# A change to a kernel

A Trainium2 kernel in raw Bass. Each change is traced through the code before it is run; then its result is given, and at the end why.

## The inputs

From the reference program:

~~~python
D_MODEL = 1024
BATCH = 1
SEQ = 512
DEPTH = 4
N_MIXERS = 3
N_FOX_LAYERS = (DEPTH + 2) // 3
N_GLA_LAYERS = (DEPTH + 1) // 3
N_GDN_LAYERS = DEPTH // 3
RMS_EPS = 1e-6
FOX_HEADS = 8
FOX_HEAD_DIM = D_MODEL // FOX_HEADS
FOX_WIDTH = FOX_HEADS * FOX_HEAD_DIM
FOX_BLOCK = 128
FOX_FGATE_BIAS = 3.0
FOX_IN_DIM = 4 * FOX_WIDTH + FOX_HEADS
GLA_HEADS = 4
GLA_KEY_DIM = D_MODEL // 2 // GLA_HEADS
GLA_VAL_DIM = D_MODEL // GLA_HEADS
GLA_WIDTH = GLA_HEADS * GLA_VAL_DIM
GLA_RANK = 16
GLA_TAU = 16.0
GLA_CHUNK = 64
GLA_IN_DIM = 2 * GLA_HEADS * GLA_KEY_DIM + 2 * GLA_WIDTH + GLA_RANK
GDN_QK_HEADS = 4
GDN_V_HEADS = 8
GDN_HEAD_DIM = D_MODEL // GDN_V_HEADS
GDN_WIDTH = GDN_V_HEADS * GDN_HEAD_DIM
GDN_CONV = 4
GDN_CHUNK = 64
GDN_CONV_DIM = 2 * GDN_QK_HEADS * GDN_HEAD_DIM + GDN_WIDTH
GDN_IN_DIM = GDN_CONV_DIM + GDN_WIDTH + 2 * GDN_V_HEADS
DEPTH_2 = 2
CHUNK = 64
Q_BLOCK = 128
N_MIXERS_2 = 2
ATTN_HEADS = 8
ATTN_HEAD_DIM = 64
ROPE_DIM = ATTN_HEAD_DIM // 4
def setup_inputs(seed=0):
    out = dict(first_inputs(seed))
    for name, value in second_inputs(seed + 1).items():
        if name != "x":
            out[name + "_2"] = value
    return out
def setup_inputs(seed=0):
    import zlib
    import numpy as np
    out = dict(_drawn_inputs(seed))
    spreads = {}
    factors = {'fox_q_gain': 8.0,
     'fox_k_gain': 8.0,
     'gla_o_gain': 3.705,
     'gdn_o_gain': 5.068,
     'attn_lambda_q1_2': 171.264,
     'attn_lambda_q2_2': 8.0,
     'attn_lambda_k2_2': 8.0,
     'attn_subln_g_2': 126.862,
     'attn_lambda_k1_2': 8.0}
    for name, (base, spread) in spreads.items():
        noise = np.random.default_rng([zlib.crc32(name.encode()), seed]).standard_normal(out[name].shape)
        drawn = base * np.exp(spread * noise) if base else spread * noise
        out[name] = jnp.asarray(drawn.astype(out[name].dtype))
    for name, factor in factors.items():
        out[name] = (out[name] * factor).astype(out[name].dtype)
    return out
~~~

## The kernel

This version passes the check below. Parts that the changes do not touch are left out, as marked.

~~~python
from contextlib import ExitStack
import concourse.bass as bass
import numpy as np
from concourse import mybir
F32 = mybir.dt.float32
F32R = mybir.dt.float32r
BF16 = mybir.dt.bfloat16
ALU = mybir.AluOpType
ACT = mybir.ActivationFunctionType
AX = mybir.AxisListType.X
P = 128
SEQ = 512
D = 1024
# ... lines 14 to 22 left out
GDN_QK = 4
GDN_V = 8
ATTN_HEADS = 8
CHUNK = 64
# ... lines 27 to 51 left out
SCORE_BANKS = ((0, 1), (2, 3), (4, 7))
# ... lines 53 to 67 left out
        for tt in range(TT):
# ... lines 69 to 72 left out
def lane(tt, g):
    return 2 * (tt % 2) + g
def rotary_tables():
    half = 8
    inv = np.power(np.float32(500000.0), -np.arange(0, 2 * half, 2, dtype=np.float32) / np.float32(2 * half))
    angle = np.arange(SEQ, dtype=np.float32)[None, :] * inv[:, None].astype(np.float32)
    table = np.zeros((2, P, SEQ), np.float32)
    table[0] = 1.0
    for c in range(0, P, P // 2):
        for m, sign in enumerate((-1.0, 1.0)):
            table[0, c + half * m:c + half * m + half] = np.cos(angle)
            table[1, c + half * m:c + half * m + half] = sign * np.sin(angle)
    return table
# ... lines 86 to 93 stand in the diff
    at = dict(pair=0, full=0, filled=0, act=0, dve=0, gated=0, small=0, loads=0, rms=0, roots=0,
              squares=0, norms=0, added=0, ln=0, mixer={})
    def stage(kind, pairs=0, panels=0, full=0, filled=0, act=0, dve=0, gated=0,
              small=0, loads=0, rms=0, roots=0, squares=0, norms=0, added=0, ln=0, **more):
        st = dict(kind=kind, panels=panels, n_full=full, n_act=act, n_dve=dve, **{k: at[k] for k in at if k != "mixer"})
# ... lines 99 to 101 left out
        before = stages[-1] if stages else None
# ... lines 103 to 108 left out
        earlier = [s["norm"] for s in stages if "norm" in s]
# ... lines 110 to 132 left out
    def project(weights, layer, col, panels, rows, by, to, gated=0, sides=()):
# ... lines 134 to 176 left out
def six_mixer_stack(nc, t, out):
# ... lines 178 to 180 left out
    with ctx:
        base = -(-nc.sbuf_base // 64) * 64
        KB = 1024
        def sb(name, offset_kb, shape, dt=F32):
# ... lines 185 to 191 left out
        buf_a = sb("A", 96, [P, 8, SEQ])
# ... lines 193 to 209 left out
        ident = sb("identity", C0, [P, P])
        ones = sb("ones", C0 + .5, [P, P])
        tri = sb("triangle", C0 + 1, [P, P])
        chunk_tri = sb("chunk_triangle", C0 + 1.5, [P, P])
# ... lines 214 to 222 left out
        cols = sb("columns", C0 + 4.5, [P, 96])
# ... lines 224 to 250 left out
        key_rows = sb("key_rows", 64, [P, TT, GDN_QK * P])
        wq = [sb(f"w_and_queries_{m}", (80, 112)[m], [P, GDN_V, 4, CHUNK]) for m in range(2)]
        k_dec = [heads(f"keys_decayed_{m}", 88 + 4 * m) for m in range(2)]
        qk_dec = [heads(f"scores_decayed_{m}", 120 + 4 * m) for m in range(2)]
        solve_tiles = [[heads(f"{n}_{parity}", at + 4 * m) for m, n in enumerate(
            ("cross_blocks", "inverse_transposed", "solve_1", "solve_2", "solve_3", "solve_4"))]
            for parity, at in enumerate((16, 160))]
        delta_state = heads("delta_state", 184)
# ... lines 259 to 265 stand in the diff
        out_squares = sb("gdn_out_squares", 199.25, [P, P])
        selector = sb("row_selector", 192, [P, 16, P])
        gated_conv = sb("gated_convolution", 198, [P, SEQ])
        q_t = sb("queries", 160, [P, FOX_HEADS, SEQ])
        k_t = sb("keys", 176, [P, FOX_HEADS, SEQ])
# ... lines 271 to 286 left out
        bank = [ctx.enter_context(nc.psum_tensor(f"bank{n}", [P, SEQ], F32)) for n in range(8)]
        def sem(name):
            return ctx.enter_context(nc.semaphore(name))
# ... lines 290 to 317 left out
        small_split = sem("small_weights_split")
        small_full = sem("small_logits_full")
        squares_done = sem("squares_done")
        squares_used = sem("squares_used")
        root_in = sem("root_wanted")
        root_out = sem("root_done")
        rows_r = sem("norm_rows_done")
        fox = {n: sem("fox_" + n) for n in (
            "consts", "logits", "log", "cum_rows", "cum_split", "squares", "sums", "rows", "rows_turned", "q_taken", "k_taken",
            "v_taken", "z_taken", "silu", "scores", "exps", "normed", "max", "turned", "turned_used", "out_full",
            "out_taken")}
        diff = {n: sem("attn_" + n) for n in (
            "lam_in", "lam_out", "copied", "rotated", "v_taken", "scores", "max", "exps", "mixed", "turned", "turned_used", "weighed",
            "out_taken", "squares", "sums", "logs", "roots", "normed", "rows", "rows_turned")}
        fox_rsqrt = sem("fox_head_norms_done")
        gla = {n: sem("gla_" + n) for n in (
            "low_rows", "gates", "abs", "log", "sums", "decays", "keys", "keys_turned", "keys_rows",
            "inner_full", "inner", "out_full", "out_taken", "update", "state", "z_taken", "spread")}
        gdn = {n: sem("gdn_" + n) for n in (
            "silu", "rows", "turned", "logits", "logs", "g", "sums", "columns", "exps", "factors", "spread", "qk_ready", "keys_full",
            "keys_rows", "z_taken", "values_full", "values_rows", "selector", "out_squares", "out_means", "out_roots", "out_normed", "out_turned")}
# ... lines 339 to 344 stand in the diff
            for name, steps in (("act", ACT_STEPS), ("dve", DVE_STEPS)):
                if n in steps and name in also:
                    eng.wait_ge(solve[name][lane(tt, g)], len(steps) * (tt // 2) + steps.index(n) + 1)
        def small_columns(name, layer, c0, n):
# ... lines 349 to 393 left out
        def wait_bank(eng, st, j, b):
            if b < 3:
                eng.wait_ge(bank_full, st["full"] + 3 * j + b + 1)
            else:
                eng.wait_ge(w_used[1], st["pair"] + j + 1)
        block = ctx.enter_context(nc.Block())
        @block.sync
        def _(sp):
            for tt in range(TT):
                sp.dma_start(x[:, tt], t["x"][0, tt * P:tt * P + P]).then_inc(x_loaded[tt], 16)
            def load_slot(pair, odd, parts):
                if not (isinstance(pair, int) and pair == 0):
                    sp.wait_ge(w_split, 8 * pair - 4 + 4 * odd)
                for dst, src in parts:
                    sp.dma_start(raw[:, odd][dst], src).then_inc(w_loaded[odd], 16)
# ... lines 409 to 470 left out
        def _(pool):
            pool.memset(ident[:], 0.0).then_inc(pool_step, 1)
# ... lines 473 to 482 left out
            pool.affine_select(out=mask2_b[0:CHUNK], in_=mask2_b[0:CHUNK], compare_op=ALU.is_ge, fill=NEG,
                               base=CHUNK - 1, pattern=[[-1, P]], channel_multiplier=0).then_inc(consts, 1)
# ... lines 485 to 487 left out
            pool.tensor_copy(ident_b[:], ident[:]).then_inc(consts, 1)
            pool.memset(pick[:, 15:16], 1.0).then_inc(consts, 1)
            pool.tensor_copy(chunk_tri[:], tri[:]).then_inc(pool_step, 1)
            pool.wait_ge(pool_step, 6)
            pool.memset(chunk_tri[0:CHUNK, CHUNK:], 0.0).then_inc(consts, 1)
# ... lines 493 to 503 left out
        def _(pe):
# ... lines 505 to 544 left out
            def panel(pair, four, hi, lo, rows, wait_set, begin=dict, between=None, after_ln=False, turned=0):
                halves = 2 if between else 1
# ... lines 547 to 652 left out
            def turn_rows(nth, src, tt, by_pair=False):
                pe.wait_ge(rows_ready, TT * nth + tt + 1)
                for g in range(2):
                    for k in range(4):
                        kt = 4 * g + k
                        dst = bank[2 * tt + g][:, k * P:k * P + P]
                        if by_pair:
                            at = (kt % 2) * 2 * P + (tt % 2) * P
                            dst = bank[4 * (tt // 2) + kt // 2][:, at:at + P]
                        ins = pe.transpose(dst, src[:, tt, kt * P:kt * P + P], ident[:])
                    ins.then_inc(fill_full, 1)
            def small_logits(st, dst):
                pe.wait_ge(small_split, st["small"])
# ... lines 666 to 691 left out
            def spread(st, n, counter, freed, n_rows, dst, norm=0):
                if n >= 4:
                    pe.wait_ge(gated_raw, st["gated"] + freed(n))
                pe.matmul(dst[:], selector[0:n_rows, n], scratch(st, norm)["reciprocals"][0:n_rows], start=True, stop=True).then_inc(counter, 1)
# ... lines 696 to 702 left out
            for st in stages:
# ... lines 704 to 711 left out
                if kind == "join":
# ... lines 713 to 792 left out
                    by_pair = st["norm"] in ("ln1", "ln2") and not st["last"]
# ... lines 794 to 800 left out
                if kind == "fox":
# ... lines 802 to 844 left out
                    def scores(n):
# ... lines 846 to 848 left out
                        dst, keys = bank[2 + n % 3], (i + 1) * P
# ... lines 850 to 903 left out
                if kind == "attn":
                    def head_block(p, pos, odd):
# ... lines 906 to 913 left out
                        dst = bank[pos] if p == 2 else bank[(4, 7)[pos % 2]]
                        piece(st["pair"] + p, HEAD_ORDER[pos], odd, dst, False)
                    def pair_scores(n):
# ... lines 917 to 924 left out
                        keys = (i + 1) * P
# ... lines 926 to 979 left out
                if kind == "gla":
# ... lines 981 to 989 left out
                    pe.wait_ge(gla["keys"], GLA_HEADS)
# ... lines 991 to 1053 left out
                if kind == "gdn":
# ... lines 1055 to 1076 left out
                    def turn_values(n):
# ... lines 1078 to 1080 left out
                        for i in range(4):
                            ins = pe.transpose(bank[4 + g][:, i * P:i * P + P],
                                               buf_b[:, 4 * g + i, tt * P:tt * P + P], ident[:])
# ... lines 1084 to 1088 left out
                    for tt in range(TT):
                        if tt >= 2:
                            pe.wait_ge(gdn["keys_rows"], tt - 1)
                        for h in range(GDN_QK):
                            ins = pe.transpose(bank[6 + tt % 2][:, h * P:h * P + P],
                                               buf_a[:, GDN_QK + h, tt * P:tt * P + P], ident[:])
                        ins.then_inc(gdn["keys_full"], 1)
                        turn_values(4 + tt)
                    pe.wait_ge(gdn["factors"], 1)
                    def build(tt, g):
                        if tt >= 2:
                            solved(pe, g, tt - 2, LAST_STEP)
                        at = slice(tt * P, tt * P + P)
                        for i in range(4):
                            ins = pe.matmul(bank[lane(tt, g)][:, i * P:i * P + P], selector[0:GDN_V, 4 * g + i],
# ... lines 1104 to 1128 stand in the diff
                        if n == 1:
                            pe.wait_ge(solve["prepared"][lane(tt, g)], 5 * (tt // 2) + 3)
                            step(tt, g, n, x1, None, True)
                        if n == 2:
                            after(1)
                            step(tt, g, n, x2, x1)
                        if n == 3:
                            step(tt, g, n, x1, x2)
                        if n == 4:
                            after(2)
                            step(tt, g, n, x3, inverse)
# ... lines 1140 to 1159 left out
                        if n == 12:
                            after(10, 11)
                            step(tt, g, n, x1, x4)
                        if n == 13:
                            step(tt, g, n, inverse, None, True)
                        if n == 14:
                            after(12)
                            step(tt, g, n, x3, x2)
                        if n == 15:
                            after(13, 14)
                            step(tt, g, n, x4, x2)
# ... lines 1171 to 1177 stand in the diff
                        tt, half = c // 2, c % 2
                        solved(pe, g, tt, 16)
                        if c == 0:
                            pe.wait_ge(gdn["selector"], 1)
                        else:
                            pe.wait_ge(recur["state"][g], c)
                        pe.wait_ge(solve["prepared"][lane(tt, g)], 5 * (tt // 2) + 4)
# ... lines 1185 to 1191 left out
                    def write_state(c, g):
                        tt, rows = c // 2, slice(CHUNK * (c % 2), CHUNK * (c % 2) + CHUNK)
                        pe.wait_ge(recur["v_new"][g], c + 1)
                        if c < 2 * TT - 1:
                            for i in range(4):
                                ins = pe.matmul(bank[6 + g][:, i * P:i * P + P], k_dec[tt % 2][rows, 4 * g + i],
                                                v_new[rows, 4 * g + i], start=True, stop=True)
# ... lines 1199 to 1205 stand in the diff
                        if turn == 0:
                            build(tt, g)
                        if turn == 1:
                            products(tt, g)
# ... lines 1210 to 1217 left out
        def _(act):
            steps = [0]
            def link(ins):
                steps[0] += 1
                ins.then_inc(act_step, 1)
                act.wait_ge(act_step, steps[0])
            def load_norm(norm, which, last):
                vectors = [(norm_w, "norm_w")] if norm == "rms" else [(norm_w, norm + "_g_2"), (norm_b, norm + "_b_2")]
                for dst, name in vectors:
                    act.dma_start(dst[:], across(t[name][which])).then_inc(rows_loaded, 16)
# ... lines 1228 to 1232 left out
            def load_vectors(st):
                if st["gated"]:
                    act.wait_ge(gated_low, st["gated"])
                for dst, src in prep_loads(st):
                    with nc.allow_non_contiguous_dma(reason="a few kilobytes of small vectors"):
                        act.dma_start(dst, src).then_inc(mixer_loaded, 16)
            def weights_high(pair, odd):
# ... lines 1240 to 1243 left out
                act.activation(w_hi[:, odd], raw[:, odd], ACT.Copy).then_inc(w_high, 1)
            def high(st, h):
# ... lines 1246 to 1249 left out
                act.activation(g_hi[:, h], gated_tile(st, h)[:], ACT.Copy).then_inc(gated_high, 1)
# ... lines 1251 to 1258 left out
            def square_tiles(st, tiles, base=0, norm=0):
                squares = scratch(st, norm)["squares"]
                for k, src in enumerate(tiles):
# ... lines 1262 to 1266 left out
                    act.activation(o, src, ACT.Square).then_inc(squares_done, 1)
            def behind(st, n):
                if st["to"] == "gate G":
                    high(st, n)
                else:
                    act.wait_ge(dve_freed, st["dve"] + n + 1)
                    dst = buf_a[:, n] if n < 8 else buf_b[:, n - 8]
                    act.activation(dst, dst, ACT.Silu).then_inc(gdn["silu"], 1)
            def side(st, name):
# ... lines 1276 to 1284 left out
                if name == "gdn turned":
                    act.wait_ge(gdn["logits"], 1)
                    link(act.activation(small[:, 1], small[:, 1], ACT.Exp, scale=-1.0))
                    act.activation(small[:, 1], small[:, 1], ACT.Ln, bias=1.0).then_inc(gdn["logs"], 1)
                    act.activation(vec[:, 0:32], vec[:, 0:32], ACT.Exp).then_inc(gdn["logs"], 1)
                    act.activation(small[:, 5], small[:, 5], ACT.Sigmoid).then_inc(gdn["logs"], 1)
                if name == "gdn sums":
                    act.wait_ge(gdn["columns"], 1)
                    act.activation(small[:, 4], small[:, 2], ACT.Exp).then_inc(gdn["exps"], 1)
                    act.activation(small[:, 3], small[:, 3], ACT.Exp).then_inc(gdn["exps"], 1)
# ... lines 1295 to 1297 left out
            for st in stages:
# ... lines 1299 to 1393 left out
                if kind == "project":
                    func, name = (ACT.Silu if "silu" in st["to"] else ACT.Copy), st["to"].split()[-1]
                    dst = {"A": buf_a, "B": buf_b, "C": buf_c, "D": buf_d}.get(name)
# ... lines 1397 to 1412 left out
                if kind == "ffn_up":
                    def up(j, four, first=False):
                        weights_high(st["pair"] + j + 1, 0)
                        for m in range(2):
                            full = (bank_full, st["full"] + 3 * j + m + 1)
                            wait_all(act, full, *([] if first else [(dve_freed, st["dve"] + 2 * j + m - 1)]))
                            act.activation(gate_act[:, m], bank[4 * four + m][:], ACT.Silu).then_inc(act_freed, 1)
                        weights_high(st["pair"] + j + 1, 1)
                        for m in range(2):
# ... lines 1422 to 1424 left out
                            act.activation(o, hidden[:, m], ACT.Copy).then_inc(h_high, 1)
# ... lines 1426 to 1429 left out
                if kind == "fox":
# ... lines 1431 to 1443 left out
                    def exponentials(n):
# ... lines 1445 to 1448 left out
                        keys = (i + 1) * P
# ... lines 1450 to 1460 left out
                    def take_out(h):
                        act.wait_ge(fox["out_full"], 8 * nth + h + 1)
                        act.activation(q_t[:, h], bank[7][:], ACT.Copy).then_inc(fox["out_taken"], 1)
                    def behind_chunk(c, odd):
                        p, b = 4 + c // 4, c % 4
                        if not FOX_ROWS[p] and odd:
                            z = 4 * (p // 7) + b
                            wait_bank(act, st, p, b)
                            act.activation(buf_d[:, z], bank[c % 2][:], ACT.Copy).then_inc(fox["z_taken"], 1)
# ... lines 1470 to 1513 left out
                if kind == "attn":
# ... lines 1515 to 1520 left out
                    def take_head(p, pos):
# ... lines 1522 to 1525 left out
                        src = bank[pos] if p == 2 else bank[(4, 7)[pos % 2]]
                        act.activation(rotary_in[:], src[:], ACT.Copy).then_inc(diff["copied"], 1)
                    def pair_exponentials(n):
                        i = n % TT
                        keys = (i + 1) * P
                        for c in range(2):
# ... lines 1532 to 1535 left out
                            src = bank[SCORE_BANKS[score_slot(n)][c]]
# ... lines 1537 to 1539 left out
                    def take_pair(n):
                        keys = (n % TT + 1) * P
# ... lines 1542 to 1546 left out
                    def take_out(h):
                        act.wait_ge(diff["weighed"], TT * h + TT)
                        act.activation(buf_d[:, h], bank[5][:], ACT.Copy).then_inc(diff["out_taken"], 1)
# ... lines 1550 to 1593 left out
                if kind == "gla":
# ... lines 1595 to 1599 left out
                    for tt in range(TT):
                        act.wait_ge(gla["keys_turned"], tt + 1)
                        if tt == 0:
                            act.wait_ge(gla["keys"], GLA_HEADS)
                        act.activation(k_rows[:, tt], bank[4 + tt % 2][:], ACT.Copy).then_inc(gla["keys_rows"], 1)
# ... lines 1605 to 1631 left out
                if kind == "gdn":
# ... lines 1633 to 1638 left out
                    square_tiles(st, [buf_a[:, n] for n in range(2)])
                    take_gate(2)
                    weights_high(st["pair"] + 1, 0)
                    square_tiles(st, [buf_a[:, n] for n in range(2, 8)], base=2)
                    weights_high(st["pair"] + 1, 1)
                    inverse_root(st, 0, 8)
                    for n in range(3, 7):
                        take_gate(n)
                    take_gate(7)
                    for tt in range(TT):
                        act.wait_ge(gdn["keys_full"], tt + 1)
# ... lines 1650 to 1676 stand in the diff
                        act.wait_ge(recur["out_full"][g], c + 1)
                        act.activation(u_rows[rows, tt, 4 * g:4 * g + 4],
                                       bank[4 + g][OTHER[c % 2]].rearrange("p (a n) -> p a n", n=P), ACT.Copy)\
                            .then_inc(recur["out_free"][g], 1)
# ... lines 1681 to 1692 left out
                    for tt, g, turn in staggered():
# ... lines 1694 to 1701 left out
                        if (tt, g) == (2, 1) and turn in (TURNS, TURNS + 2):
                            for early in range(2):
                                act.wait_ge(solve["full"][lane(2, early)], 2 * n_full)
# ... lines 1705 to 1716 left out
        def _(dve):
            steps = [0]
            def link(ins):
                steps[0] += 1
                ins.then_inc(dve_step, 1)
                dve.wait_ge(dve_step, steps[0])
            def low(st, h):
                dve.wait_ge(gated_high, st["gated"] + h + 1)
                dve.tensor_tensor(g_lo[:, h], gated_tile(st, h)[:], g_hi[:, h].bitcast(F32), ALU.subtract).then_inc(gated_low, 1)
# ... lines 1726 to 1734 left out
            def norm_rows(st, src, n_rows, count, eps, norm=0, base=0, n_squares=16):
                dve.wait_ge(squares_used, st["squares"] + base + n_squares)
                u, y, t = [scratch(st, norm)[n][0:n_rows] for n in ("mean_squares", "reciprocals", "newton")]
                dve.tensor_scalar(u, src[0:n_rows], 1.0 / count, eps, ALU.mult, ALU.add).then_inc(root_in, 1)
# ... lines 1739 to 1749 left out
            def prep(st):
                dve.wait_ge(mixer_loaded, 16 * st["loads"])
                n = {"fox": FOX_HEADS, "gla": GLA_RANK, "gdn": 2 * GDN_V}.get(st["layer_kind"])
                if n:
                    link(dve.memset(s_pair[:].bitcast(F32), 0.0))
                    link(dve.tensor_copy(s_pair[:, :, 0:n], s_raw[:, :, 0:n]))
                    dve.tensor_tensor(s_pair[:, :, 32:32 + n], s_raw[:, :, 0:n], s_pair[:, :, 0:n].bitcast(F32),
                                      ALU.subtract).then_inc(small_split, 1)
# ... lines 1758 to 1772 left out
            def side(st, name, four):
                last = bank[4 * four + 3]
                if name.endswith("logits"):
                    n = {"gla": GLA_RANK, "gdn": 2 * GDN_V}[name.split()[0]]
                    dve.wait_ge(small_full, st["small"])
# ... lines 1778 to 1797 left out
                    dve.tensor_tensor_scan(x_, resets[:], a_, 0.0, ALU.mult, ALU.add).then_inc(gla["sums"], 1)
# ... lines 1799 to 1821 left out
            for st in stages:
                kind, nth = st["kind"], st["nth"]
                if kind in ("fill", "join"):
# ... lines 1825 to 1865 left out
                    def transposed_low(tt):
                        if st["last"]:
                            return
                        for n in (2 * tt, 2 * tt + 1):
# ... lines 1870 to 1872 left out
                            dve.tensor_tensor(xt_lo[at], bank[n][:].rearrange("p (k n) -> p k n", k=4),
                                              xt_hi[at].bitcast(F32), ALU.subtract).then_inc(dve_freed, 1)
                    def add(tt):
                        if kind == "fill":
                            return
                        for j in range(2):
                            if 2 * tt + j < 7:
                                dve.wait_ge(bank_full, st["full"] + 2 * tt + j + 1)
# ... lines 1881 to 1960 left out
                if kind == "project":
                    to = st["to"]
                    for j in range(st["panels"]):
                        if j < len(st.get("sides", ())) and st["sides"][j]:
                            side(st, st["sides"][j], j % 2)
                        for b in range(4 if st.get("by", "dve") == "dve" else 0):
                            wait_bank(dve, st, j, b)
                            src = bank[4 * (j % 2) + b]
                            n = 4 * j + b
                            if to in ("A", "B", "C"):
                                dst = {"A": buf_a, "B": buf_b, "C": buf_c}[to]
                                o = c_rows[:, b, COLS * j:COLS * j + COLS] if st["rows"] else dst[:, n]
                                dve.tensor_copy(o, src[:]).then_inc(dve_freed, 1)
# ... lines 1974 to 1984 left out
                            if to == "gated conv":
# ... lines 1986 to 1988 left out
                                dve.tensor_tensor(buf_a[:, n], buf_a[:, n], src[:], ALU.mult).then_inc(dve_freed, 1)
                                dve.wait_ge(dve_freed, st["dve"] + n + 1)
                                taps(buf_b[:, n], buf_a[:, n], [cols[:, 8 * k + n:8 * k + n + 1] for k in range(3)])
                            if to == "gate G":
# ... lines 1993 to 1995 left out
                                dve.tensor_tensor(gated_conv[:], buf_b[:, n], src[:], ALU.mult).then_inc(dve_freed, 1)
                    if to == "gate G":
                        low(st, KT - 1)
                if kind == "ffn_up":
                    def up(j, four, first=False):
                        for m in range(2):
                            if m == 0:
                                dve.wait_ge(bank_full, st["full"] + 3 * j + 3)
# ... lines 2004 to 2010 left out
                        for m in range(2):
# ... lines 2012 to 2015 left out
                            dve.tensor_tensor(o, hidden[:, m], hi.bitcast(F32), ALU.subtract).then_inc(h_low, 1)
# ... lines 2017 to 2020 left out
                if kind == "fox":
# ... lines 2022 to 2048 left out
                    def forget_sums():
                        logits = bank[7]
                        dve.wait_ge(small_full, st["small"])
# ... lines 2052 to 2066 left out
                        dve.tensor_tensor(cum_split[32:32 + FOX_HEADS], cum_rows[0:FOX_HEADS],
                                          cum_split[0:FOX_HEADS].bitcast(F32), ALU.subtract).then_inc(fox["cum_split"], 1)
# ... lines 2069 to 2119 left out
                if kind == "attn":
# ... lines 2121 to 2125 left out
                    def pair_max(n):
                        for c in range(2):
# ... lines 2128 to 2133 left out
                            src = bank[SCORE_BANKS[score_slot(n)][c]]
# ... lines 2135 to 2145 left out
                    def rotate(p, pos):
                        c, h = 4 * (p - 2) + pos, 2 * (p - 2) + pos // 2
                        dst, scale = (buf_b[:, h], 1.0) if pos % 2 else (buf_a[:, h], 64 ** -.5)
# ... lines 2149 to 2153 left out
                        dve.tensor_tensor(dst, dst, rotary_sin[:], ALU.add).then_inc(diff["rotated"], 1)
# ... lines 2155 to 2197 left out
                    for h in range(ATTN_HEADS):
# ... lines 2199 to 2201 left out
                        dve.scalar_tensor_tensor(g_lo[:, h], bank[6 + h % 2][:], cols[:, 1:2], g_hi[:, h].bitcast(F32),
                                                 ALU.mult, ALU.subtract).then_inc(gated_low, 1)
                if kind == "gla":
                    dve.wait_ge(w_used[1], st["pair"])
                    for h in range(GLA_HEADS):
# ... lines 2207 to 2212 left out
                        dve.tensor_tensor(o, k, d_[:, :, CHUNK - 1:CHUNK].to_broadcast([P, 8, CHUNK]), ALU.mult)\
                            .then_inc(gla["keys"], 1)
                    def mask(tt):
# ... lines 2216 to 2220 left out
                    for c in range(7):
# ... lines 2222 to 2226 left out
                        for g in range(2):
                            dve.wait_ge(gla["update"], 2 * c + g + 1)
                            for h in (2 * g, 2 * g + 1):
                                o = slice(h * 256, h * 256 + 256)
                                src = bank[6 + g][:, (h % 2) * 256:(h % 2) * 256 + 256]
# ... lines 2232 to 2256 left out
                if kind == "gdn":
                    def wide(ap, n=P):
                        return ap.unsqueeze(2).to_broadcast([P, ap.shape[1], n])
                    def four_of(b):
                        return bank[b][:].rearrange("p (a n) -> p a n", n=P)
# ... lines 2262 to 2265 left out
                    for n in range(8):
                        dve.wait_ge(gdn["spread"], n + 1)
                        dve.scalar_tensor_tensor(buf_a[:, n], buf_a[:, n], float(P) ** -.5 if n < GDN_QK else 1.0,
                                                 bank[4 + n % 2][:], ALU.mult, ALU.mult).then_inc(gdn["qk_ready"], 1)
                    for n in range(2 * TT):
                        tt, g = divmod(n, 2)
                        dve.wait_ge(gdn["values_full"], n + 1)
                        dve.tensor_tensor(u_rows[:, tt, 4 * g:4 * g + 4], four_of(4 + g),
                                          wide(small[:, 5, tt * GDN_V + 4 * g:tt * GDN_V + 4 * g + 4]), ALU.mult)\
                            .then_inc(gdn["values_rows"], 1)
                    dve.wait_ge(gdn["keys_rows"], TT)
# ... lines 2277 to 2310 stand in the diff
                                .then_inc(solve["prepared"][lane(tt, g)], 1)
                        if turn == 4:
                            keys = key_rows[:, tt, 2 * g * P:(2 * g + 2) * P].rearrange("p (a n) -> p a n", n=P)
                            link(dve.tensor_tensor(by_pair(k_dec[m][:, four]), paired(keys),
                                                   by_pair(wide(small[:, 3, at])), ALU.mult))
                            dve.wait_ge(solve["decays"][lane(tt, g)], 3 * u + 2)
                            link(dve.tensor_copy(chunk_decay[:, tt, four], x3[:, four, CHUNK - 1::CHUNK]))
# ... lines 2318 to 2334 stand in the diff
                            o = other = inverse[:, four]
                        if n == 17:
                            ins = dve.tensor_copy(u_rows[:, tt, four], src)
                        else:
                            ins = dve.tensor_tensor(o, other, src, ALU.add)
                        ins.then_inc(solve["dve"][lane(tt, g)], 1)
                        if n == 14:
                            at = slice(tt * GDN_V + 4 * g, tt * GDN_V + 4 * g + 4)
                            keys = key_rows[:, tt, 2 * g * P:(2 * g + 2) * P].rearrange("p (a n) -> p a n", n=P)
                            dve.tensor_tensor(by_pair(x3[:, four]), paired(keys), by_pair(wide(small[:, 4, at])), ALU.mult)\
                                .then_inc(solve["prepared"][lane(tt, g)], 1)
                    def new_values(c, g):
# ... lines 2347 to 2350 left out
                        dve.tensor_tensor(v_new[rows, four], u_rows[rows, tt, four], four_of(4 + g)[rows], ALU.subtract)\
                            .then_inc(recur["v_new"][g], 1)
# ... lines 2353 to 2369 left out
                    def out_normalise(tt, h0, n):
                        o, at = u_rows[:, tt, h0:h0 + n], tt * GDN_V + h0
                        dve.tensor_tensor(o, o, wide(out_norms[:, 1, at:at + n]), ALU.mult).then_inc(gdn["out_normed"], 1)
# ... lines 2373 to 2440 left out
~~~

## The check

Each version is built for the chip and then run in the instruction-level simulator with its race detector on. The run must end, and the outputs must be finite and agree with the reference within bounds. A version can fail by a data race, a semaphore race, a deadlock, NaN or inf, wrong values, a read of memory that it has not written, or a refusal by the build. The simulator fills memory that was never written with NaN and refuses most reads of bytes that still belong to an earlier tile. The race detector takes semaphore waits and drains, with what follows from them, as order. Queue order serves between TensorE's matmuls and transposes, except in the row-tile case below; on another engine it does not order a compute instruction's write after an earlier compute instruction's read, whatever the distance. It also counts as data races, when nothing orders them, two engines on one PSUM bank and 32-partition quadrant, reads included; two matmuls from different row tiles of one tiling mode into one bank and quadrant; and two Pool instructions in which different Q7 cores both read or both write the same 16 partitions, the cores being counted from each operand's start partition. A wait on an engine's compute instruction covers its earlier compute instructions. Most reads of SBUF or PSUM bytes last written under another tensor's name are refused, padding included.

## Change 1, to the kernel above

~~~diff
--- before.py
+++ after.py
@@ -86,8 +86,9 @@
 def block_masks():
     row, col = np.arange(P)[:, None], np.arange(P)[None, :]
     same = row // CHUNK == col // CHUNK
-    block = row // 16 == col // 16
-    return np.stack([block & (col < row), same & ~block & (col < row), same]).astype(np.float32)
+    r, c = row % CHUNK, np.arange(CHUNK)[None, :]
+    block = r // 16 == c // 16
+    return np.stack([np.hstack([block & (c < r), r <= c]), np.hstack([~block & (c < r), r == c]), same]).astype(np.float32)
 PREP_LOADS = {"fox": 4, "gla": 4, "gdn": 9, "attn": 7, "conv": 3}
 def plan(layers):
     stages = []
@@ -259,7 +260,9 @@
         v_new = heads("values_new", 188)
         u_rows = buf_c[:].rearrange("p (t c) (a n) -> p t (c a) n", t=TT, n=P)
         masks = sb("block_masks", 196, [P, 3, P])
-        in_block, across_blocks, same_chunk = masks[:, 0], masks[:, 1], masks[:, 2]
+        in_block, across_blocks, same_chunk = masks[:, 0, 0:CHUNK], masks[:, 1, 0:CHUNK], masks[:, 2]
+        own_tri, own_identity = masks[:, 0, CHUNK:], masks[:, 1, CHUNK:]
+        halves = [slice(CHUNK * c, CHUNK * c + CHUNK) for c in range(2)]
         small = sb("gate_columns", 197.5, [P, 8, 32])
         chunk_decay = sb("chunk_decay", 198.5, [P, TT, GDN_V, 2])
         out_norms = sb("gdn_out_norms", 198.75, [P, 4, 32])
@@ -339,6 +342,10 @@
         solve = {n: [sem(f"gdn_{n}_{q}") for q in range(4)] for n in (
             "full", "prepared", "decays", "act", "dve")}
         n_full = 2 + LAST_STEP
+        def own_chunk(parity):
+            return [v[:, :, 0:CHUNK] for v in solve_tiles[parity]]
+        def four_own(q):
+            return bank[q][:, 0:4 * CHUNK].rearrange("p (a n) -> p a n", n=CHUNK)
         recur = {n: [sem(f"gdn_{n}_{g}") for g in range(2)] for n in (
             "ws", "v_new", "update", "state", "out_full", "out_free")}
         def solved(eng, g, tt, n, also=("act", "dve")):
@@ -1104,25 +1111,30 @@
                                             cum_rows[0:GDN_V, at], start=True, stop=True)
                         ins.then_inc(solve["full"][lane(tt, g)], 1)
                     def products(tt, g):
-                        at = slice(tt * P, tt * P + P)
                         pe.wait_ge(solve["decays"][lane(tt, g)], 3 * (tt // 2) + 2)
-                        for i in range(2):
-                            k = buf_a[:, GDN_QK + 2 * g + i, at]
-                            pe.matmul(bank[lane(tt, g)][:, i * P:i * P + P], k, k, start=True, stop=True)
-                        for i in range(2):
-                            ins = pe.matmul(bank[lane(tt, g)][:, (2 + i) * P:(3 + i) * P], buf_a[:, GDN_QK + 2 * g + i, at],
-                                            buf_a[:, 2 * g + i, at], start=True, stop=True)
+                        for m in range(2):
+                            for i in range(2):
+                                for c in range(2):
+                                    at = slice(tt * P + CHUNK * c, tt * P + CHUNK * c + CHUNK)
+                                    right = buf_a[:, (0 if m else GDN_QK) + 2 * g + i, at]
+                                    ins = pe.matmul(bank[lane(tt, g)][halves[c], (2 * m + i) * CHUNK:(2 * m + i + 1) * CHUNK],
+                                                    buf_a[:, GDN_QK + 2 * g + i, at], right, start=True, stop=True)
                         ins.then_inc(solve["full"][lane(tt, g)], 1)
                     def step(tt, g, n, left, right, flip=False):
                         if n > 1:
                             solved(pe, g, tt, n - 1)
                         for i in range(4):
-                            h, o = 4 * g + i, bank[lane(tt, g)][:, i * P:i * P + P]
-                            ins = pe.transpose(o, left[:, h], ident[:]) if flip else \
-                                pe.matmul(o, left[:, h], right[:, h], start=True, stop=True)
+                            for c, rows in enumerate(halves):
+                                h, o = 4 * g + i, four_own(lane(tt, g))[rows, i]
+                                if n == 16:
+                                    o = bank[lane(tt, g)][:, i * P + CHUNK * c:i * P + CHUNK * c + CHUNK]
+                                if n == 17:
+                                    o = bank[lane(tt, g)][rows, i * P:i * P + P]
+                                ins = pe.matmul(o, left[rows, h], own_identity[rows] if flip else right[rows, h],
+                                                start=True, stop=True)
                         ins.then_inc(solve["full"][lane(tt, g)], 1)
                     def solve_step(tt, g, n):
-                        cross, inverse, x1, x2, x3, x4 = solve_tiles[tt % 2]
+                        cross, inverse, x1, x2, x3, x4 = own_chunk(tt % 2)
                         def after(*earlier):
                             for e in earlier:
                                 solved(pe, g, tt, e)
@@ -1171,7 +1183,7 @@
                         if n == 16:
                             after(15)
                             pe.wait_ge(solve["prepared"][lane(tt, g)], 5 * (tt // 2) + 5)
-                            step(tt, g, n, x3, x1)
+                            step(tt, g, n, solve_tiles[tt % 2][4], x1)
                         if n == 17:
                             step(tt, g, n, x1, u_rows[:, tt])
                     def read_state(c, g):
@@ -1199,7 +1211,7 @@
                             ins.then_inc(recur["update"][g], 1)
                         for i in range(4):
                             ins = pe.matmul(bank[4 + g][OTHER[c % 2], i * P:i * P + P],
-                                            qk_dec[tt % 2][rows, 4 * g + i, rows], v_new[rows, 4 * g + i], start=False,
+                                            qk_dec[tt % 2][rows, 4 * g + i, 0:CHUNK], v_new[rows, 4 * g + i], start=False,
                                             stop=i == 3, skip_group_check=True)
                         ins.then_inc(recur["out_full"][g], 1)
                     for tt, g, turn in staggered():
@@ -1650,27 +1662,28 @@
                         act.activation(key_rows[:, tt], bank[6 + tt % 2][:], ACT.Copy).then_inc(gdn["keys_rows"], 1)
                     def decays(tt, g):
                         s, four, u = solve["decays"][lane(tt, g)], slice(4 * g, 4 * g + 4), tt // 2
-                        cross, inverse, x1, x2, x3, x4 = solve_tiles[tt % 2]
+                        cross, inverse, x1, x2, _, x4 = own_chunk(tt % 2)
+                        x3 = solve_tiles[tt % 2][4]
                         act.wait_ge(solve["prepared"][lane(tt, g)], 5 * u + 1)
                         act.activation(x2[:, four], x2[:, four], ACT.Exp, scale=-1.0).then_inc(s, 1)
                         act.activation(x3[:, four], bank[lane(tt, g)][:].rearrange("p (a n) -> p a n", n=P), ACT.Exp)\
                             .then_inc(s, 1)
                         act.wait_ge(solve["prepared"][lane(tt, g)], 5 * u + 2)
-                        o = qk_dec[tt % 2][:, four]
+                        o = qk_dec[tt % 2][:, four, 0:CHUNK]
                         act.activation(o, o, ACT.Exp).then_inc(s, 1)
                     def take_step(tt, g, n):
                         four = slice(4 * g, 4 * g + 4)
                         act.wait_ge(solve["full"][lane(tt, g)], n_full * (tt // 2) + 2 + n)
                         if n == 2:
                             act.wait_ge(solve["prepared"][lane(tt, g)], 5 * (tt // 2) + 4)
-                        cross, inverse, x1, x2, x3, x4 = solve_tiles[tt % 2]
+                        cross, inverse, x1, x2, x3, x4 = own_chunk(tt % 2)
                         dst = {1: x2, 2: x3, 3: x4, 5: x1, 6: x2, 8: x3, 10: x4, 11: x1, 12: x3, 13: x4, 15: x1}
                         if n == 16:
                             act.activation(wq[tt % 2][:, four, 0::3],
                                            bank[lane(tt, g)][:].rearrange("p (a c n) -> p a c n", c=2, n=CHUNK), ACT.Copy)\
                                 .then_inc(solve["act"][lane(tt, g)], 1)
                         else:
-                            act.activation(dst[n][:, four], bank[lane(tt, g)][:].rearrange("p (a n) -> p a n", n=P), ACT.Copy)\
+                            act.activation(dst[n][:, four], four_own(lane(tt, g)), ACT.Copy)\
                                 .then_inc(solve["act"][lane(tt, g)], 1)
                     def take_out(c, g):
                         tt, rows = c // 2, slice(CHUNK * (c % 2), CHUNK * (c % 2) + CHUNK)
@@ -2277,34 +2290,37 @@
                     dve.tensor_copy(small[:, 7], small[:, 4]).then_inc(gdn["factors"], 1)
                     dve.wait_ge(gdn["values_rows"], 2 * TT)
                     def paired(ap):
-                        return ap.unsqueeze(2).to_broadcast([P, 2, 2, P])
+                        return ap.unsqueeze(2).to_broadcast([P, 2, 2, ap.shape[2]])
                     def by_pair(ap):
                         return ap.rearrange("p (a b) n -> p a b n", b=2)
                     def masked(mask):
-                        return mask.unsqueeze(1).to_broadcast([P, 4, P])
+                        return mask.unsqueeze(1).to_broadcast([P, 4, CHUNK])
                     def build(tt, g, turn):
                         four, at = slice(4 * g, 4 * g + 4), slice(tt * GDN_V + 4 * g, tt * GDN_V + 4 * g + 4)
-                        kq, m = bank[lane(tt, g)][:].rearrange("p (c a n) -> p c a n", c=2, n=P), tt % 2
-                        cross, inverse, x1, x2, x3, x4 = solve_tiles[m]
+                        kq, m = bank[lane(tt, g)][:, 0:4 * CHUNK].rearrange("p (c a n) -> p c a n", c=2, n=CHUNK), tt % 2
+                        cross, inverse, x1, x2, _, x4 = own_chunk(m)
+                        x3, decayed_qk = solve_tiles[m][4], qk_dec[m][:, four, 0:CHUNK]
                         u = tt // 2
                         if turn == 0:
                             dve.wait_ge(solve["full"][lane(tt, g)], n_full * (tt // 2) + 1)
                             if tt >= 2:
                                 dve.wait_ge(recur["out_full"][g], 2 * (tt - 1))
-                            link(dve.tensor_tensor(x1[:, four], four_of(lane(tt, g)), wide(small[:, 2, at]), ALU.subtract))
+                            for c, rows in enumerate(halves):
+                                ins = dve.tensor_tensor(x1[rows, four], four_of(lane(tt, g))[rows, :, halves[c]],
+                                                        wide(small[:, 2, at], CHUNK)[rows], ALU.subtract)
+                            link(ins)
                             dve.tensor_scalar(x2[:, four], x1[:, four], 0.0, None, ALU.max)\
                                 .then_inc(solve["prepared"][lane(tt, g)], 1)
-                            dve.tensor_scalar(qk_dec[m][:, four], x1[:, four], 0.0, None, ALU.min)\
+                            dve.tensor_scalar(decayed_qk, x1[:, four], 0.0, None, ALU.min)\
                                 .then_inc(solve["prepared"][lane(tt, g)], 1)
                         if turn == 2:
                             dve.wait_ge(solve["full"][lane(tt, g)], n_full * u + 2)
                             dve.wait_ge(solve["decays"][lane(tt, g)], 3 * u + 1)
                             link(dve.tensor_tensor(by_pair(x2[:, four]), by_pair(x2[:, four]), paired(kq[:, 0]), ALU.mult))
-                            link(dve.tensor_tensor(x2[:, four], x2[:, four], wide(small[:, 6, at]), ALU.mult))
+                            link(dve.tensor_tensor(x2[:, four], x2[:, four], wide(small[:, 6, at], CHUNK), ALU.mult))
                         if turn == 3:
                             dve.wait_ge(solve["decays"][lane(tt, g)], 3 * u + 3)
-                            link(dve.tensor_tensor(by_pair(qk_dec[m][:, four]), by_pair(qk_dec[m][:, four]),
-                                                   paired(kq[:, 1]), ALU.mult))
+                            link(dve.tensor_tensor(by_pair(decayed_qk), by_pair(decayed_qk), paired(kq[:, 1]), ALU.mult))
                             link(dve.tensor_tensor(cross[:, four], x2[:, four], masked(across_blocks), ALU.mult))
                             dve.wait_ge(solve["prepared"][lane(tt, g)], 5 * u + 2)
                             dve.tensor_tensor(x1[:, four], x2[:, four], masked(in_block), ALU.mult)\
@@ -2318,17 +2334,18 @@
                             link(dve.tensor_tensor(by_pair(wq[m][:, four, 1:3].rearrange("p a c n -> p a (c n)")),
                                                    paired(buf_a[:, 2 * g:2 * g + 2, tt * P:tt * P + P]),
                                                    by_pair(x3[:, four]), ALU.mult))
-                            dve.tensor_tensor(qk_dec[m][:, four], qk_dec[m][:, four], masked(chunk_tri[:]), ALU.mult)\
+                            dve.tensor_tensor(decayed_qk, decayed_qk, masked(own_tri), ALU.mult)\
                                 .then_inc(solve["prepared"][lane(tt, g)], 1)
                     def take_step(tt, g, n):
                         four = slice(4 * g, 4 * g + 4)
-                        src = four_of(lane(tt, g))
-                        cross, inverse, x1, x2, x3, x4 = solve_tiles[tt % 2]
+                        src = four_of(lane(tt, g)) if n == 17 else four_own(lane(tt, g))
+                        cross, inverse, x1, x2, _, x4 = own_chunk(tt % 2)
+                        x3 = solve_tiles[tt % 2][4]
                         dve.wait_ge(solve["full"][lane(tt, g)], n_full * (tt // 2) + 2 + n)
                         if n in ACT_STEPS:
                             solved(dve, g, tt, n, ("act",))
                         if n in (1, 11):
-                            o, other = (inverse if n == 1 else x2)[:, four], masked(ident[:])
+                            o, other = (inverse if n == 1 else x2)[:, four], masked(own_identity)
                         elif n == 14:
                             o = other = x2[:, four]
                         else:
~~~

### Trace

1. The diff in order.
 - `block_masks` packs four [128, 64] tables into two [128, 128] planes; `same` stays third.
 - Mask views: `in_block`, `across_blocks`, `own_tri`, `own_identity` over `masks`, plus the list `halves`.
 - Helpers `own_chunk` (first 64 columns of each solve tile) and `four_own` (bank columns 0 to 255 as four blocks of 64).
 - PE `products`: eight matmuls, each 64 output partitions by 64 columns.
 - PE `step`: eight matmuls with 64 contraction rows, special outputs for n = 16 and 17, and transposes replaced by a product with `own_identity`.
 - PE step 16 takes the full `solve_tiles[tt % 2][4]`; the output product reads `qk_dec[..., 0:CHUNK]`.
 - ACT `decays` and `take_step`: compact tiles, full x3 for the exponential.
 - DVE `build` and `take_step`: compact tiles, two subtractions by halves, `own_tri` in place of `chunk_tri`.

2. Mask shapes. `row % CHUNK` is [128, 1] and `np.arange(CHUNK)[None, :]` is [1, 64], so each comparison is [128, 64]. Each `hstack` gives [128, 128], and `same` is [128, 128], so the stack is [3, 128, 128], as before. For row 70, r = 6: `block & (c < r)` marks columns 0 to 5, and `r == c` marks column 6. That is the local index within its chunk, which is what a compact tile needs.

3. Does PE read `own_identity` before it has landed? The first reader is step 1, behind `pe.wait_ge(solve["prepared"][lane(tt, g)], 5 * (tt // 2) + 3)`. That third increment sits on the DVE product with `masked(in_block)`, which reads the same tensor `masks`. PE is therefore behind the load that DVE is behind. The printed wait closes this, given the load wait that DVE already needs.

4. DVE `build`, turn 0. For c = 0, rows 0:64 take bank columns 0:64 of each head; for c = 1, rows 64:128 take 64:128. Operands are [64, 4, 64], and `wide(small[:, 2, at], CHUNK)[rows]` is [64, 4, 64]. Only the second instruction goes through `link`; a wait on it covers the earlier one. Both halves of x1 are written before `tensor_scalar` reads them. The `prepared` count is still two here.

5. `products`. For m = 0, i = 0: c = 0 writes partitions 0:64, columns 0:64; c = 1 writes partitions 64:128, columns 0:64. The last one, m = 1, i = 1, writes columns 192:256. Contraction is over all 128 partitions, so every matmul uses one row tile and differs only in column tile. Output partition starts 0 and 64 are legal. The DVE view `(c a n)` with c = 2, n = 64 finds m first and i second, which matches. One increment remains, on the last matmul. Does a later `start=True` spoil an earlier block? The Trainium skill's PSUM page says the start flag clears the written bits, not the data, and no block here accumulates, so nothing is lost.

6. `step` for ordinary n. `left[rows, h]` is [64, 64] and `right[rows, h]` is [64, 64]. For c = 0 the operands lie on partitions 0:64 and the output on 0:64; for c = 1 both are on 64:128. These are different row tiles, but the output quadrants are {0, 1} and {2, 3}. One bank in different quadrants is allowed, so these pairs are clean. In flip mode, `left.T @ I` gives `left.T` per chunk, the same result as the transpose of a block-diagonal matrix.

7. `step` for n = 17. The output is `bank[lane][rows, i*P:i*P+P]`, left `x1[rows, h]` is [64, 64], and right is `u_rows[rows, tt h]`, [64, 128]. Outputs again split by quadrant pairs. The DVE reads it through `four_of`, all 512 columns, all written.

8. `step` for n = 16. The override is `o = bank[lane(tt, g)][:, i * P + CHUNK * c:i * P + CHUNK * c + CHUNK]`. Left is `solve_tiles[tt % 2][4][rows, h]`, [64, 128]; right is `x1[rows, h]`, [64, 64]. So M = 128, and the output covers partitions 0:128. With tt = 0, g = 0 the bank is 0:
 - i = 0, c = 0: operands on partitions 0:64, output all four quadrants, columns 0:64.
 - i = 0, c = 1: operands on partitions 64:128, output all four quadrants, columns 64:128.
 - i = 1, c = 0: back to row tile 0, columns 128:192, and so on to i = 3, c = 1, columns 448:512.
 Both row tiles write bank 0 in every quadrant.

9. Is anything between those matmuls that orders them? The loops `for i in range(4)` and `for c, rows in enumerate(halves)` hold no wait, and the only increment follows the last matmul. Do disjoint columns help? The conflict is by bank and quadrant, not by address. The Trainium skill's PSUM page states that two TensorE writes from different row tiles of one tiling mode into one bank and quadrant raise the collision error, and that software must keep them apart. Both have tile size 64 rows by 128 columns, so the mode is the same. Queue order does not serve across row tiles. The suspicion stands.

10. Was this arrangement present before? The removed line had `left[:, h]` with 128 contraction rows, a single row tile, so no such pair existed. `write_state` does use `k_dec[...][rows]` with 128 output partitions, but a call uses one `rows` only, and its v_new wait depends on work for that chunk. The new pair has no such wait.

11. Remaining places. ACT step 16 reads the whole bank as `(a c n)`, matching the column layout, after `full`. `x3` is full in the exponential, in `chunk_decay[... CHUNK - 1::CHUNK]` and in the step 14 product; PE steps reading it as 64 columns get the compact part written at steps 2, 8 and 12. `decayed_qk` is written, masked by `own_tri` and read at 0:CHUNK only. Semaphore increments per step are unchanged, so no wait loses its source. Operand sizes are all legal: 64 rows starting at 0 or 64.

12. Weighing. Values, counts and shapes trace through consistently, and no build refusal shows. The step 16 pair is issued adjacently for every (tt, g), on every schedule, from two row tiles into the same bank and quadrants with nothing ordering them. The expectation is a reported PSUM bank conflict at the first step 16, before any output comparison.

Verdict before the run: it fails with a data race (chance of passing: 6 in 100).

### Result

The version failed with a data race.

~~~text
PsumBankConflict: PSUM bank conflict (core 0): PE WRITE(bank0) and the earlier PE WRITE(bank0) both use PSUM bank 0, partitions 0-31, and nothing orders them: the earlier instruction is PE instruction #3303 and engine PE is only synchronized with PE instructions through #3282. PSUM collision: two Tensor Engine matmuls from different row tiles (stationary operands at SBUF partitions 0 and 64, tiling mode 64x128) write the same PSUM bank quadrant (partitions 0-127 and 0-127) without ordering. The PE array runs different row tiles of one tiling mode concurrently; on trn2 this is NRT error 1004 (PSUM_COLLISION) at 4 or more fp32 columns per matmul and silently wrong sums at 1-2 columns.
Prior Instruction I-4576 :  PE Matmult wait:S[gdn_act_0]>=11 out=[dt.float32@bank0_set:[[512, 128], [1, 64]]] in=[dt.float32@solve_1_0_119_set:[[1024, 64], [1, 64]], dt.float32@solve_3_0_121_set:[[1024, 64], [1, 128]]] start_tensor_calc=True stop_tensor_calc=True tile_size=(64, 128) tile_position=(0, 0) 
Current Instruction I-4577 :  PE Matmult out=[dt.float32@bank0_set+64:[[512, 128], [1, 64]]] in=[dt.float32@solve_1_0_119_set+65536:[[1024, 64], [1, 64]], dt.float32@solve_3_0_121_set+65536:[[1024, 64], [1, 128]]] start_tensor_calc=True stop_tensor_calc=True tile_size=(64, 128) tile_position=(64, 0) 
~~~

## Trying a fix

Steps 8 and 9 found it: I-4576 and I-4577 are the `n == 16` pair, row tiles (0, 0) and (64, 0), both writing bank 0, partitions 0-127. A repair needs a counted wait between chunks; every other step's chunks write separate quadrants.

~~~diff
--- before.py
+++ after.py
@@ -339,5 +339,6 @@
         gdn = {n: sem("gdn_" + n) for n in (
             "silu", "rows", "turned", "logits", "logs", "g", "sums", "columns", "exps", "factors", "spread", "qk_ready", "keys_full",
-            "keys_rows", "z_taken", "values_full", "values_rows", "selector", "out_squares", "out_means", "out_roots", "out_normed", "out_turned")}
+            "keys_rows", "z_taken", "values_full", "values_rows", "selector", "out_squares", "out_means", "out_roots", "out_normed", "out_turned",
+            "first_chunk")}
         solve = {n: [sem(f"gdn_{n}_{q}") for q in range(4)] for n in (
             "full", "prepared", "decays", "act", "dve")}
@@ -1121,9 +1122,14 @@
                                                     buf_a[:, GDN_QK + 2 * g + i, at], right, start=True, stop=True)
                         ins.then_inc(solve["full"][lane(tt, g)], 1)
+                    first_chunks = [0]
                     def step(tt, g, n, left, right, flip=False):
                         if n > 1:
                             solved(pe, g, tt, n - 1)
-                        for i in range(4):
-                            for c, rows in enumerate(halves):
+                        for c, rows in enumerate(halves):
+                            if n == 16 and c == 1:
+                                first_chunks[0] += 1
+                                ins.then_inc(gdn["first_chunk"], 1)
+                                pe.wait_ge(gdn["first_chunk"], first_chunks[0])
+                            for i in range(4):
                                 h, o = 4 * g + i, four_own(lane(tt, g))[rows, i]
                                 if n == 16:
~~~

All four first-chunk products of step 16 now complete before a product from row tile 64 starts, so the pair is ordered. The counter follows PE issue order, and its increment precedes its wait, so no deadlock arises. `full` still rises once per step. The new risks are one more semaphore against the limit and a fault in the compact layout that the early stop hid; the traced shapes and waits make that less likely. Chance of passing: 86 in 100.

The patched version passed the check.

The run confirms that the conflict is gone and that no other fault hid behind it in the simulator; the patched version was not run on a chip. The patch cures the fault with one counted wait per step 16. The try is too strict where it says that a repair needs such a wait: outputs of the two chunks in different banks would not conflict either. It gives up the overlap of the two row tiles within that step. The swapped loops also reorder the products of every other step, where the fault did not need it; no run tested that hunk alone.

## Why change 1 failed

The deciding rule stands in the message and on the PSUM page of the Trainium skill: two row tiles of one tiling mode must not write one bank and quadrant unordered, whatever the columns. Before the change, each product in `step` contracted over all 128 rows in a single row tile, so queue order was enough.

A chip would be harmed: the PSUM page gives error 1004 at 4 or more fp32 columns, and these matmuls have 64.

The trace in hindsight. The verdict before the run was right, and steps 8 and 9 decided it.

Step 11 is false where it says of the operand sizes "all legal: 64 rows starting at 0 or 64": the `products` operands `buf_a[:, ..., at]` have 128 rows, as step 5 itself states. This does not touch the cause.

Step 3 rested on a load wait that stands in `prep`. The pass of the patched version settles in the simulator the doubts over the masks, `own_identity`, `products`, step 17 and the compact tiles, since the patch changes at most the order of their products. The chip behaviour of those parts is not run.

To carry over. When TensorE products of one tiling mode run from different row tiles, such as halves of the contraction rows at partitions 0 and 64, check whether they write the same PSUM bank and quadrant, and if so look for a semaphore wait or a drain that orders them; disjoint columns and queue order do not help.
